# A change to a kernel

A Trainium2 kernel in Tile for eight cores. Each change is traced through the code before it is run; then its result is given, and at the end why.

## The inputs

From the reference program:

~~~python
D_MODEL = 2048
BATCH = 1
SEQ = 512
DEPTH = 1
D_MIX = D_MODEL
WIDTH_A = D_MIX // 2
WIDTH_B = D_MIX - WIDTH_A
CHUNK = 128
HEADS_A = 8
DH_A = WIDTH_A // HEADS_A
HEADS_B = 16
DH_B = WIDTH_B // HEADS_B
Q_BLOCK = 128
EPS = 1e-6
SPLIT_SIZES = (WIDTH_A, WIDTH_A, WIDTH_A, WIDTH_B, WIDTH_B, WIDTH_B, WIDTH_B, HEADS_B)
D_IN = sum(SPLIT_SIZES)
kernel_name = "hybrid_gmlp_forgetting_attn_block"
_drawn_inputs = setup_float32
def setup_float32(seed: int = 0) -> dict:
    key = jax.random.key(0)
    ks = jax.random.split(key, 16)
    f32 = jnp.float32
    nrm = lambda k, shape: jax.random.normal(k, shape, dtype=f32)
    row_scale = (1.0 / jnp.sqrt(jnp.arange(1, CHUNK + 1, dtype=f32)))[None, None, :, None]
    b_f = jnp.linspace(1.0, 5.0, HEADS_B, dtype=f32)[None, :] + 0.1 * nrm(ks[11], (DEPTH, HEADS_B))
    return {
        "x": nrm(ks[0], (BATCH, SEQ, D_MODEL)),
        "c": nrm(ks[1], (BATCH, D_MODEL)),
        "norm_g": 1.0 + 0.1 * nrm(ks[2], (DEPTH, D_MODEL)),
        "w_ada": nrm(ks[3], (DEPTH, D_MODEL, 3 * D_MODEL)) * D_MODEL ** -0.5,
        "b_ada": 0.01 * nrm(ks[4], (DEPTH, 3 * D_MODEL)),
        "w_in": nrm(ks[5], (DEPTH, D_MODEL, D_IN)) * D_MODEL ** -0.5,
        "ln_v_g": 1.0 + 0.1 * nrm(ks[6], (DEPTH, WIDTH_A)),
        "ln_v_b": 0.01 * nrm(ks[7], (DEPTH, WIDTH_A)),
        "w_s": nrm(ks[8], (DEPTH, HEADS_A, CHUNK, CHUNK)) * row_scale,
        "b_s": 1.0 + 0.1 * nrm(ks[9], (DEPTH, HEADS_A, CHUNK)),
        "b_f": b_f,
        "w_out": nrm(ks[10], (DEPTH, D_MIX, D_MODEL)) * D_MIX ** -0.5,
        "final_g": 1.0 + 0.1 * nrm(ks[12], (D_MODEL,)),
    }
def setup_float32(seed=0):
    import zlib
    import numpy as np
    out = dict(_drawn_inputs(seed))
    spreads = {}
    factors = {'b_ada': 4.974, 'ln_v_b': 8.0}
    for name, (base, spread) in spreads.items():
        noise = np.random.default_rng([zlib.crc32(name.encode()), seed]).standard_normal(out[name].shape)
        drawn = base * np.exp(spread * noise) if base else spread * noise
        out[name] = __import__('jax').numpy.asarray(drawn.astype(out[name].dtype))
    for name, factor in factors.items():
        out[name] = (out[name] * factor).astype(out[name].dtype)
    return out
def setup_inputs():
    return {k: jnp.asarray(v).astype(jnp.bfloat16) for k, v in setup_float32(0).items()}
~~~

## The kernel

This version passes the check below.

~~~python
from contextlib import ExitStack
from concourse import mybir
import concourse.bass as bass
bf = mybir.dt.bfloat16
f32 = mybir.dt.float32
i32 = mybir.dt.int32
ACT = mybir.ActivationFunctionType
ALU = mybir.AluOpType
AX = mybir.AxisListType
ET = mybir.EngineType
PS = bass.MemoryType.PSUM
EPS = 1e-6
NEG = -1.0e30
def input_shard_spec():
    r = ("core_a", "core_b", "hbm")
    return {
        "c": (None, r),
        "w_ada": (None, r, None),
        "ln_v_g": (None, r),
        "ln_v_b": (None, r),
        "w_s": (None, r, None, None),
        "b_s": (None, r, None),
        "b_f": (None, r),
        "w_out": (None, None, r),
        "final_g": (r,),
    }
def kernel(tc, ins, outs):
    nc = tc.nc
    x, c, w_ada, b_ada, w_in = ins["x"], ins["c"], ins["w_ada"], ins["b_ada"], ins["w_in"]
    out = outs[0]
    V, S, T, G, D = nc.vector, nc.scalar, nc.tensor, nc.gpsimd, nc.sync
    dep = lambda a, b: tc.add_manual_dep(
        a.ins, b.ins.name, mybir.DependencyInfo(mybir.DependencyClass.Sync, mybir.DependencyReason.DATA), reason="order")
    with ExitStack() as es:
        sb = es.enter_context(tc.tile_pool(name="sb", bufs=1))
        rot = es.enter_context(tc.tile_pool(name="rot", bufs=2))
        pz = es.enter_context(tc.tile_pool(name="pz", bufs=4, space=PS))
        pq = es.enter_context(tc.tile_pool(name="pq", bufs=2, space=PS))
        pt = es.enter_context(tc.tile_pool(name="pt", bufs=1, space=PS))
        pm = es.enter_context(tc.tile_pool(name="pm", bufs=1, space=PS))
        def t(shape, dt, name):
            return sb.tile(shape, dt, name=name)
        modr = [t([128, 8, 16], f32, f"modr{s}") for s in range(2)]
        xq = [t([128, 4, 8, 64], bf, f"xq{q}") for q in range(4)]
        str_ = t([128, 8, 8], f32, "statr")
        gr = t([128, 8, 2], f32, "gater")
        yr = [t([128, 8, 2, 128], bf, f"yr{i}") for i in range(4)]
        fr = [t([128, 8, 129], f32, f"fr{i}") for i in range(4)]
        ident = t([128, 128], bf, "ident")
        G.memset(ident[:], 0.0)
        G.affine_select(out=ident[:], in_=ident[:], compare_op=ALU.not_equal, fill=1.0, base=0,
                        pattern=[[-1, 128]], channel_multiplier=1)
        eps = t([128, 1], f32, "eps")
        G.memset(eps[:], EPS)
        ones = t([128, 128], f32, "ones")
        G.memset(ones[:], 1.0)
        triu = t([128, 128], f32, "triu")
        G.affine_select(out=triu[:], in_=ones[:], compare_op=ALU.is_ge, fill=0.0, base=0,
                        pattern=[[1, 128]], channel_multiplier=-1)
        mneg = t([128, 128], bf, "mneg")
        G.memset(mneg[:], 0.0)
        G.affine_select(out=mneg[:], in_=mneg[:], compare_op=ALU.is_ge, fill=NEG, base=0,
                        pattern=[[-1, 128]], channel_multiplier=1)
        idf = t([128, 128], f32, "idf")
        G.tensor_copy(out=idf[:], in_=ident[:])
        qa = t([128, 4, 2, 68], bf, "qa")
        ka = t([128, 4, 2, 68], bf, "ka")
        G.memset(qa[:], 1.0)
        scr = t([128, 4], f32, "scr")
        es.enter_context(nc.allow_low_precision(reason="bf16 data path"))
        cc = es.enter_context(tc.collective(
            replica_groups=[list(range(8))],
            shared_outs=[b[:] for b in (*modr, *xq, str_, gr, *yr, *fr)], sems=16))
        sems = list(cc.sems)
        def bcast(o, i, **kw):
            s = sems.pop(0)
            n = cc.remote_dma_broadcast_einops(o, i, remote_sem=s, **kw)
            cc.wait_inc(s, n, acquire=[o])
        es.enter_context(tc.manual_schedule(engines={ET.PE, ET.Activation, ET.DVE, ET.SP}))
        chain = []
        def load(o, i, gate=3):
            d = D.dma_start(out=o, in_=i)
            if len(chain) >= gate:
                dep(d, chain[-gate])
            chain.append(d)
            return d
        pidS = S.partition_id()
        xown = t([64, 2048], bf, "xown")
        S.dma_start(out=xown[:], in_=x[0, bass.ds(pidS * 64, 64), :])
        S.activation(out=scr[:, 0:1], in_=eps[:], func=ACT.Gelu)
        pack = t([66, 128], bf, "pack")
        wada = [t([128, 2, 2, 1024], bf, f"wada{s}") for s in range(2)]
        wadg = t([128, 2, 2048], bf, "wadg")
        ada_src = w_ada[0, :, 0:4096].rearrange("(k p) (g h c) -> p h k g c", p=128, g=2, h=2)
        load(wada[0][:, 0, 0], ada_src[:, 0, 0, 0], 99)
        D.dma_start(out=pack[64:66, :], in_=c[0, :].rearrange("(k p) -> k p", p=128))
        D.dma_start(out=pack[0:48, :], in_=b_ada[0, :].rearrange("(k p) -> k p", p=128))
        D.dma_start(out=pack[48:64, :], in_=ins["norm_g"][0, :].rearrange("(k p) -> k p", p=128))
        load(wada[0][:, 0, 1], ada_src[:, 0, 0, 1], 99)
        load(wada[0][:, 1], ada_src[:, 0, 1], 99)
        pid = D.partition_id()
        w1 = t([128, 16, 386], bf, "w1")
        w2 = t([128, 16, 512], bf, "w2")
        wsrc = w_in[0, :, 0:7168].rearrange("(k p) (g c) -> p k g c", p=128, c=1024)[:, :, :, bass.ds(pid * 128, 128)]
        fsrc = w_in[0, :, bass.ds(pid * 2 + 7168, 2)].rearrange("(k p) c -> p k c", p=128)
        def ld1(k, n):
            for i, g in enumerate((1, 3, 4)):
                load(w1[:, k:k + n, i * 128:(i + 1) * 128], wsrc[:, k:k + n, g])
        def ld2(k, n):
            for i, g in enumerate((0, 2, 5, 6)):
                load(w2[:, k:k + n, i * 128:(i + 1) * 128], wsrc[:, k:k + n, g])
        load(w1[:, :, 384:386], fsrc)
        ld1(0, 4)
        load(wada[1][:, 0], ada_src[:, 1, 0])
        load(wada[1][:, 1], ada_src[:, 1, 1])
        ld1(4, 4)
        ld1(8, 4)
        ld1(12, 4)
        ld2(0, 4)
        ld2(4, 4)
        ld2(8, 4)
        ld2(12, 4)
        bsT = t([128, 1], bf, "bsT")
        lng = t([128, 128], bf, "lng")
        lnb = t([128, 128], bf, "lnb")
        bfb = t([128, 2], bf, "bfb")
        wsn = t([128, 128], bf, "wsn")
        fgb = t([128, 256], bf, "fgb")
        S.dma_start(out=bfb[:], in_=ins["b_f"][0, :].unsqueeze(0).to_broadcast([128, 2]))
        S.dma_start(out=wsn[:], in_=ins["w_s"][0, 0])
        S.dma_start(out=bsT[:], in_=ins["b_s"][0, 0, :].unsqueeze(1))
        bgb = t([128, 256], bf, "bgb")
        wo = t([128, 16, 256], bf, "wo")
        xs = t([128, 4, 256], bf, "xs")
        load(wadg[:], w_ada[0, :, 4096:6144].rearrange("(k p) c -> p k c", p=128))
        load(bgb[:], b_ada[0, bass.ds(pid * 256 + 4096, 256)].unsqueeze(0).to_broadcast([128, 256]))
        load(lng[:], ins["ln_v_g"][0, :].unsqueeze(0).to_broadcast([128, 128]))
        load(lnb[:], ins["ln_v_b"][0, :].unsqueeze(0).to_broadcast([128, 128]))
        load(wo[:, 0:8], ins["w_out"][0, 0:1024].rearrange("(k p) c -> p k c", p=128))
        load(wo[:, 8:16], ins["w_out"][0, 1024:2048].rearrange("(k p) c -> p k c", p=128))
        load(xs[:], x[0, :, bass.ds(pid * 256, 256)].rearrange("(n p) c -> p n c", p=128))
        load(fgb[:], ins["final_g"][:].unsqueeze(0).to_broadcast([128, 256]))
        ps = pt.tile([128, 68], bf, name="t")
        T.transpose(out=ps[:, 0:66], in_=pack[:], identity=ident[0:66, 0:66])
        packT = t([128, 66], f32, "packT")
        V.tensor_copy(out=packT[:], in_=ps[:, 0:66])
        th = t([128, 2], f32, "th")
        ch = t([128, 2], f32, "ch")
        cO = t([128, 2], bf, "cO")
        S.activation(out=th[:], in_=packT[:, 64:66], func=ACT.Tanh, scale=0.5)
        V.tensor_scalar(out=ch[:], in0=packT[:, 64:66], scalar1=0.5, scalar2=None, op0=ALU.mult)
        V.scalar_tensor_tensor(out=cO[:], in0=th[:], scalar=1.0, in1=ch[:], op0=ALU.add, op1=ALU.mult)
        def rsqrt_neg(y, v, p, n, tag):
            h = t([p, n], f32, tag + "h")
            w = t([p, n], f32, tag + "w")
            V.tensor_scalar(out=y.bitcast(i32), in0=v.bitcast(i32), scalar1=1, scalar2=None, op0=ALU.arith_shift_right)
            V.tensor_scalar(out=y.bitcast(i32), in0=y.bitcast(i32), scalar1=-1, scalar2=0x5F3759DF,
                            op0=ALU.mult, op1=ALU.add)
            V.tensor_scalar(out=h[:], in0=v, scalar1=0.5, scalar2=None, op0=ALU.mult)
            for _ in range(3):
                V.tensor_tensor(out=w[:], in0=y, in1=y, op=ALU.mult)
                V.tensor_tensor(out=w[:], in0=w[:], in1=h[:], op=ALU.mult)
                V.scalar_tensor_tensor(out=y, in0=w[:], scalar=-1.5, in1=y, op0=ALU.add, op1=ALU.mult)
        sq = t([64, 2048], bf, "sq")
        ssum = t([64, 2], f32, "ssum")
        S.activation(out=sq[:, 0:1024], in_=xown[:, 0:1024], func=ACT.Square, accum_out=ssum[:, 0:1])
        V.scalar_tensor_tensor(out=sq[:, 1024:2048], in0=xown[:, 1024:2048], scalar=1.0, in1=xown[:, 1024:2048],
                               op0=ALU.mult, op1=ALU.mult, accum_out=ssum[:, 1:2])
        ms_ = t([64, 1], f32, "ms_")
        rst = t([64, 1], f32, "rst")
        V.tensor_tensor(out=ms_[:], in0=ssum[:, 0:1], in1=ssum[:, 1:2], op=ALU.add)
        V.tensor_scalar(out=ms_[:], in0=ms_[:], scalar1=1.0 / 2048, scalar2=EPS, op0=ALU.mult, op1=ALU.add)
        rsqrt_neg(rst[:], ms_[:], 64, 1, "n0")
        xn = t([64, 2048], bf, "xn")
        xnT = t([128, 16, 64], bf, "xnT")
        for q in range(4):
            V.tensor_scalar(out=xn[:, q * 512:(q + 1) * 512], in0=xown[:, q * 512:(q + 1) * 512],
                            scalar1=rst[:], scalar2=-1.0, op0=ALU.mult, op1=ALU.mult)
            ps = pq.tile([128, 4, 64], bf, name="q")
            for k in range(4):
                T.transpose(out=ps[:, k, :], in_=xn[:, (q * 4 + k) * 128:(q * 4 + k + 1) * 128],
                            identity=ident[0:64, 0:64])
            S.copy(out=xnT[:, q * 4:(q + 1) * 4, :], in_=ps[:])
            bcast(xq[q][:], xnT[:, q * 4:(q + 1) * 4, :], repeat="R p k t -> S p k R t")
        hT = t([128, 16, 512], bf, "hT")
        aco = t([128, 16], f32, "aco")
        sco = t([128, 16], f32, "sco")
        def gemv(s):
            gp = pt.tile([128, 16], f32, name="t")
            for g in range(2):
                for j in range(8):
                    col = g * 8 + j
                    for kk in range(2):
                        T.matmul(out=gp[:, col:col + 1], lhsT=wada[s][:, kk, g, j * 128:(j + 1) * 128],
                                 rhs=cO[:, kk:kk + 1], start=(kk == 0), stop=(kk == 1))
            ms = t([128, 16], f32, f"ms{s}")
            S.copy(out=ms[:], in_=gp[:])
            bcast(modr[s][:], ms[:], repeat="R p f -> S p R f")
        def coef(s):
            red = t([128, 16], f32, f"red{s}")
            V.tensor_reduce(out=red[:], in_=modr[s][:].rearrange("p r f -> p f r"), axis=AX.X, op=ALU.add)
            sl = slice(s * 8, s * 8 + 8)
            V.tensor_tensor(out=sco[:, sl], in0=red[:, 0:8], in1=packT[:, s * 8:8 + s * 8], op=ALU.add)
            V.scalar_tensor_tensor(out=aco[:, sl], in0=red[:, 8:16], scalar=1.0, in1=packT[:, 16 + s * 8:24 + s * 8],
                                   op0=ALU.add, op1=ALU.add)
            V.tensor_tensor(out=aco[:, sl], in0=aco[:, sl], in1=packT[:, 48 + s * 8:56 + s * 8], op=ALU.mult)
        def make_h(k):
            V.tensor_scalar(out=hT[:, k, :], in0=xq[k // 4][:, k % 4].rearrange("p r t -> p (r t)"),
                            scalar1=aco[:, k:k + 1], scalar2=sco[:, k:k + 1], op0=ALU.mult, op1=ALU.add)
        gemv(0)
        coef(0)
        for k in range(8):
            make_h(k)
        z1 = [pz.tile([128, 512], f32, name="z") for _ in range(4)]
        def p1(k, n):
            T.matmul(out=z1[n][:, 0:386], lhsT=hT[:, k, n * 128:(n + 1) * 128], rhs=w1[:, k, :],
                     start=(k == 0), stop=(k == 15))
        for k in range(4):
            for n in range(4):
                p1(k, n)
        gemv(1)
        coef(1)
        for k in range(8, 16):
            make_h(k)
        for k in range(4, 12):
            for n in range(4):
                p1(k, n)
        wsT = t([128, 128], bf, "wsT")
        ps = pt.tile([128, 128], bf, name="t")
        T.transpose(out=ps[:], in_=wsn[:], identity=ident[:])
        V.tensor_copy(out=wsT[:], in_=ps[:])
        G.affine_select(out=wsT[:], in_=wsT[:], compare_op=ALU.is_ge, fill=0.0, base=0,
                        pattern=[[1, 128]], channel_multiplier=-1)
        va = t([128, 4, 128], f32, "va")
        vb = t([128, 4, 128], bf, "vb")
        st = t([128, 8], f32, "st")
        vsq = t([128, 128], bf, "vsq")
        fz = t([128, 4, 2], f32, "fz")
        for n in range(4):
            for k in range(12, 16):
                p1(k, n)
            V.tensor_tensor(out=fz[:, n], in0=z1[n][:, 384:386], in1=bfb[:], op=ALU.add)
            S.activation(out=va[:, n], in_=z1[n][:, 0:128], func=ACT.Gelu, accum_out=st[:, n:n + 1])
            V.tensor_scalar(out=qa[:, n, :, 0:64], in0=z1[n][:, 128:256].rearrange("p (h d) -> p h d", h=2),
                            scalar1=0.125, scalar2=None, op0=ALU.mult)
            S.copy(out=ka[:, n, :, 0:64], in_=z1[n][:, 256:384].rearrange("p (h d) -> p h d", h=2))
            V.scalar_tensor_tensor(out=vsq[:], in0=va[:, n], scalar=1.0, in1=va[:, n], op0=ALU.mult, op1=ALU.mult,
                                   accum_out=st[:, 4 + n:5 + n])
        bcast(str_[:], st[:], repeat="R p f -> S p R f")
        z2 = {}
        def p2(k, n):
            if n not in z2:
                z2[n] = pz.tile([128, 512], f32, name="z")
            T.matmul(out=z2[n][:], lhsT=hT[:, k, n * 128:(n + 1) * 128], rhs=w2[:, k, :],
                     start=(k == 0), stop=(k == 15))
        def pair(*ks):
            for k in ks:
                p2(k, 0)
                p2(k, 1)
        fa = t([128, 8], f32, "fa")
        S.activation(out=fa[:], in_=fz[:].rearrange("p n h -> p (n h)"), func=ACT.Softplus, scale=-1.0)
        S.activation(out=scr[:, 1:2], in_=eps[:], func=ACT.Exp)
        qT = t([67, 2, 512], bf, "qT")
        kT = t([67, 2, 512], bf, "kT")
        def tr(src, dst, h, eng):
            ps = pt.tile([128, 512], bf, name="t")
            for n in range(4):
                T.transpose(out=ps[0:67, n * 128:(n + 1) * 128], in_=src[:, n, h, 0:67], identity=ident[:])
            eng(out=dst[:, h, :], in_=ps[0:67, :])
        pair(0, 1, 2)
        tr(qa, qT, 0, V.tensor_copy)
        pair(3)
        tr(qa, qT, 1, V.tensor_copy)
        Fp = pm.tile([128, 512], f32, name="m")
        T.matmul(out=Fp[:, 0:8], lhsT=triu[:], rhs=fa[:], start=True, stop=False, skip_group_check=True)
        for m in range(3):
            T.matmul(out=Fp[:, 2 * m + 2:8], lhsT=ones[:],
                     rhs=fa[:, 2 * m:2 * m + 2].unsqueeze(1).to_broadcast([128, 3 - m, 2]),
                     start=False, stop=(m == 2), skip_group_check=True)
        nF = t([128, 4, 2], f32, "nF")
        Fv = Fp[:, 0:8].rearrange("p (n h) -> p n h", h=2)
        V.tensor_copy(out=ka[:, :, :, 64], in_=Fv)
        V.tensor_tensor(out=nF[:], in0=Fv, in1=ka[:, :, :, 64], op=ALU.subtract)
        V.tensor_copy(out=ka[:, :, :, 65], in_=nF[:])
        V.tensor_tensor(out=ka[:, :, :, 66], in0=nF[:], in1=ka[:, :, :, 65], op=ALU.subtract)
        pair(4)
        tr(ka, kT, 0, V.tensor_copy)
        pair(5)
        tr(ka, kT, 1, S.copy)
        PT = {}
        rs = {}
        Pt = {}
        def score(n, h):
            L = (n + 1) * 128
            sp = pq.tile([128, 512], f32, name="q")
            T.matmul(out=sp[:, 0:L], lhsT=qT[:, h, n * 128:L], rhs=kT[:, h, 0:L], start=True, stop=False,
                     skip_group_check=True)
            T.matmul(out=sp[:, n * 128:L], lhsT=ident[:], rhs=mneg[:], start=False, stop=True,
                     skip_group_check=True)
            nm = rot.tile([128, 1], f32, name="nm")
            V.tensor_reduce(out=nm[:], in_=sp[:, 0:L], axis=AX.X, op=ALU.max, negate=True)
            P = Pt[n, h] = rot.tile([128, 512], bf, name="P")
            r = rs[n, h] = t([128, 1], f32, f"rs{n}{h}")
            S.activation(out=P[:, 0:L], in_=sp[:, 0:L], func=ACT.Exp, bias=nm[:], accum_out=r[:])
        def ptr(n, h):
            L = (n + 1) * 128
            P, r = Pt[n, h], rs[n, h]
            ptp = pt.tile([128, 512], bf, name="t")
            for m in range(n + 1):
                T.transpose(out=ptp[:, m * 128:(m + 1) * 128], in_=P[:, m * 128:(m + 1) * 128], identity=ident[:])
            p = PT[n, h] = t([128, 512], bf, f"PT{n}{h}")
            (S.copy if h else V.tensor_copy)(out=p[:, 0:L], in_=ptp[:, 0:L])
            V.reciprocal(out=r[:], in_=r[:])
        units = [(n, h) for n in range(4) for h in range(2)]
        pair(6)
        score(*units[0])
        for i in range(1, 8):
            pair(6 + i)
            score(*units[i])
            ptr(*units[i - 1])
        pair(14)
        ptr(*units[7])
        pair(15)
        S.activation(out=scr[:, 2:3], in_=eps[:], func=ACT.Gelu)
        sr = t([128, 8], f32, "sr")
        mu = t([128, 4], f32, "mu")
        var = t([128, 4], f32, "var")
        rv = t([128, 4], f32, "rv")
        vl = t([128, 4, 128], bf, "vl")
        V.tensor_reduce(out=sr[:], in_=str_[:].rearrange("p r f -> p f r"), axis=AX.X, op=ALU.add)
        V.tensor_scalar(out=mu[:], in0=sr[:, 0:4], scalar1=1.0 / 1024, scalar2=None, op0=ALU.mult)
        V.tensor_tensor(out=var[:], in0=mu[:], in1=mu[:], op=ALU.mult)
        V.scalar_tensor_tensor(out=var[:], in0=sr[:, 4:8], scalar=1.0 / 1024, in1=var[:], op0=ALU.mult, op1=ALU.subtract)
        V.tensor_scalar(out=var[:], in0=var[:], scalar1=0.0, scalar2=EPS, op0=ALU.max, op1=ALU.add)
        rsqrt_neg(rv[:], var[:], 128, 4, "n1")
        V.tensor_scalar(out=rv[:], in0=rv[:], scalar1=-1.0, scalar2=None, op0=ALU.mult)
        for n in range(4):
            V.tensor_scalar(out=va[:, n], in0=va[:, n], scalar1=mu[:, n:n + 1], scalar2=rv[:, n:n + 1],
                            op0=ALU.subtract, op1=ALU.mult)
        G.tensor_tensor(out=va[:], in0=va[:], in1=lng[:].unsqueeze(1).to_broadcast([128, 4, 128]), op=ALU.mult)
        G.tensor_tensor(out=vl[:], in0=va[:], in1=lnb[:].unsqueeze(1).to_broadcast([128, 4, 128]), op=ALU.add)
        bs2 = t([128, 1], f32, "bs2")
        V.tensor_copy(out=bs2[:], in_=bsT[:])
        mx = t([128, 512], f32, "mx")
        ob = t([128, 4, 128], f32, "ob")
        yT = [t([128, 2, 128], bf, f"yT{n}") for n in range(4)]
        ys = [t([128, 256], bf, f"y{n}") for n in range(4)]
        sgs = {}
        def ev(n):
            z = z2[n]
            V.tensor_copy(out=vb[:, n], in_=z[:, 256:384])
            tg = rot.tile([128, 2, 128], f32, name="tg")
            gu = t([128, 128], f32, f"gu{n}")
            sg = t([128, 2, 128], f32, f"sg{n}")
            zz = z[:].rearrange("p (g c) -> p g c", c=128)[:, 1:4:2]
            S.activation(out=tg[:], in_=zz, func=ACT.Tanh, scale=0.5)
            S.activation(out=gu[:], in_=z[:, 0:128], func=ACT.Gelu)
            V.scalar_tensor_tensor(out=sg[:], in0=tg[:], scalar=1.0, in1=zz, op0=ALU.add, op1=ALU.mult)
            sgs[n] = (gu, sg)
        def ya(n):
            gu, sg = sgs[n]
            V.tensor_tensor(out=gu[:], in0=gu[:], in1=mx[:, n * 128:(n + 1) * 128], op=ALU.mult)
            V.tensor_tensor(out=ys[n][:, 0:128], in0=gu[:], in1=sg[:, 0], op=ALU.mult)
        def pv(n):
            o = pm.tile([128, 512], f32, name="m")
            for h in range(2):
                for m in range(n + 1):
                    T.matmul(out=o[:, h * 64:(h + 1) * 64], lhsT=PT[n, h][:, m * 128:(m + 1) * 128],
                             rhs=vb[:, m, h * 64:(h + 1) * 64], start=(m == 0), stop=(m == n))
            for h in range(2):
                V.tensor_scalar(out=ob[:, n, h * 64:(h + 1) * 64], in0=o[:, h * 64:(h + 1) * 64],
                                scalar1=rs[n, h][:], scalar2=0.5, op0=ALU.mult, op1=ALU.mult)
            V.tensor_tensor(out=ys[n][:, 128:256], in0=ob[:, n], in1=sgs[n][1][:, 1], op=ALU.mult)
        def ytr(n):
            ps = pt.tile([128, 256], bf, name="t")
            for a in range(2):
                T.transpose(out=ps[:, a * 128:(a + 1) * 128], in_=ys[n][:, a * 128:(a + 1) * 128], identity=ident[:])
            V.tensor_copy(out=yT[n][:], in_=ps[:].rearrange("p (a t) -> p a t", a=2))
            bcast(yr[n][:], yT[n][:], repeat="R p a t -> S p R a t")
        ev(0)
        ev(1)
        for k in range(3):
            p2(k, 2)
        mp = pq.tile([128, 512], f32, name="q")
        for n in range(4):
            T.matmul(out=mp[:, n * 128:(n + 1) * 128], lhsT=wsT[:], rhs=vl[:, n], start=True, stop=True)
        V.tensor_scalar(out=mx[:], in0=mp[:], scalar1=bs2[:], scalar2=0.5, op0=ALU.add, op1=ALU.mult)
        ya(0)
        for k in range(3, 6):
            p2(k, 2)
        pv(0)
        ya(1)
        for k in range(6, 9):
            p2(k, 2)
        pv(1)
        ytr(0)
        for k in range(9, 13):
            p2(k, 2)
        ytr(1)
        for k in range(13, 16):
            p2(k, 2)
        ev(2)
        ya(2)
        gp = pt.tile([128, 16], f32, name="t")
        for j in range(16):
            for kk in range(2):
                T.matmul(out=gp[:, j:j + 1], lhsT=wadg[:, kk, j * 128:(j + 1) * 128],
                         rhs=cO[:, kk:kk + 1], start=(kk == 0), stop=(kk == 1))
        gms = t([128, 16], f32, "gms")
        S.copy(out=gms[:], in_=gp[:])
        bcast(gr[:], gms[:], rearrange="R p (S j) -> S p R j")
        for k in range(0, 4):
            p2(k, 3)
        pv(2)
        for k in range(4, 8):
            p2(k, 3)
        ytr(2)
        gsum = t([128, 2], f32, "gsum")
        V.tensor_reduce(out=gsum[:], in_=gr[:].rearrange("p r f -> p f r"), axis=AX.X, op=ALU.add)
        dg = t([128, 2, 128], f32, "dg")
        for j in range(2):
            V.tensor_scalar(out=dg[:, j], in0=idf[:], scalar1=gsum[:, j:j + 1], scalar2=None, op0=ALU.mult)
        for k in range(8, 12):
            p2(k, 3)
        grow = pm.tile([128, 512], f32, name="m")
        for j in range(2):
            T.matmul(out=grow[:, j * 128:(j + 1) * 128], lhsT=ones[:], rhs=dg[:, j], start=True, stop=True)
        gate = t([128, 256], f32, "gate")
        V.tensor_tensor(out=gate[:], in0=grow[:, 0:256], in1=bgb[:], op=ALU.add)
        wog = t([128, 16, 256], bf, "wog")
        for k in range(12, 16):
            p2(k, 3)
        ev(3)
        for i in range(0, 16, 4):
            (V if i < 8 else G).tensor_tensor(out=wog[:, i:i + 4], in0=wo[:, i:i + 4],
                                              in1=gate[:].unsqueeze(1).to_broadcast([128, 4, 256]), op=ALU.mult)
        ya(3)
        S.activation(out=scr[:, 3:4], in_=eps[:], func=ACT.Sqrt)
        ops = {}
        def oproj(n, js):
            if n not in ops:
                ops[n] = pz.tile([128, 512], f32, name="z")
            for j in js:
                T.matmul(out=ops[n][:, 0:256], lhsT=yr[n][:, j % 8, j // 8, :], rhs=wog[:, j, :], start=(j == 0), stop=False)
            if js[-1] == 15:
                T.matmul(out=ops[n][:, 0:256], lhsT=ident[:], rhs=xs[:, n], start=False, stop=True)
        def oev(n):
            op = ops[n]
            snd = rot.tile([128, 129], f32, name="snd")
            junk = rot.tile([128, 256], f32, name="junk")
            S.activation(out=junk[:], in_=op[:, 0:256], func=ACT.Square, accum_out=snd[:, 128:129])
            V.tensor_tensor(out=snd[:, 0:128].bitcast(bf), in0=op[:, 0:256], in1=fgb[:], op=ALU.mult)
            bcast(fr[n][:], snd[:], repeat="R p f -> S p R f")
        def fin(n):
            sst = rot.tile([128, 1], f32, name="sst")
            V.tensor_reduce(out=sst[:], in_=fr[n][:, :, 128:129].rearrange("p r f -> p (r f)"), axis=AX.X, op=ALU.add)
            S.activation(out=sst[:], in_=sst[:], func=ACT.Sqrt, scale=1.0 / 2048, bias=eps[:])
            V.reciprocal(out=sst[:], in_=sst[:])
            o = rot.tile([128, 8, 256], bf, name="o")
            V.tensor_scalar(out=o[:], in0=fr[n][:, :, 0:128].bitcast(bf), scalar1=sst[:], scalar2=None, op0=ALU.mult)
            D.dma_start(out=out[0, n * 128:(n + 1) * 128, :], in_=o[:].rearrange("p r c -> p (r c)"))
        oproj(0, range(0, 4))
        pv(3)
        oproj(0, range(4, 8))
        ytr(3)
        oproj(0, range(8, 16))
        oev(0)
        oproj(1, range(16))
        oev(1)
        fin(0)
        oproj(2, range(16))
        oev(2)
        fin(1)
        oproj(3, range(16))
        oev(3)
        fin(2)
        fin(3)
~~~

## The check

Each version is built for the chip and then run in the instruction-level simulator with its race detector on. The run must end, and the outputs must be finite and agree with the reference within bounds. A version can fail by a data race, a semaphore race, a deadlock, NaN or inf, wrong values, a read of memory that it has not written, or a refusal by the build. The simulator fills memory that was never written with NaN and refuses most reads of bytes that still belong to an earlier tile. Tile gives a tile its slot at its first write; tiles of one tag take their slots in the order in which the code first writes them, while other ready work may be reordered; a deadlock over slots is found when the kernel is built.

## Change 1, to the kernel above

~~~diff
--- before.py
+++ after.py
@@ -34,13 +34,14 @@
     with ExitStack() as es:
         sb = es.enter_context(tc.tile_pool(name="sb", bufs=1))
         rot = es.enter_context(tc.tile_pool(name="rot", bufs=2))
+        rot3 = es.enter_context(tc.tile_pool(name="rot3", bufs=3))
         pz = es.enter_context(tc.tile_pool(name="pz", bufs=4, space=PS))
         pq = es.enter_context(tc.tile_pool(name="pq", bufs=2, space=PS))
         pt = es.enter_context(tc.tile_pool(name="pt", bufs=1, space=PS))
         pm = es.enter_context(tc.tile_pool(name="pm", bufs=1, space=PS))
         def t(shape, dt, name):
             return sb.tile(shape, dt, name=name)
-        modr = [t([128, 8, 16], f32, f"modr{s}") for s in range(2)]
+        modr = [t([128, 9, 16], f32, f"modr{s}") for s in range(2)]
         xq = [t([128, 4, 8, 64], bf, f"xq{q}") for q in range(4)]
         str_ = t([128, 8, 8], f32, "statr")
         gr = t([128, 8, 2], f32, "gater")
@@ -63,14 +64,14 @@
                         pattern=[[-1, 128]], channel_multiplier=1)
         idf = t([128, 128], f32, "idf")
         G.tensor_copy(out=idf[:], in_=ident[:])
-        qa = t([128, 4, 2, 68], bf, "qa")
-        ka = t([128, 4, 2, 68], bf, "ka")
-        G.memset(qa[:], 1.0)
+        qka = t([128, 4, 2, 2, 68], bf, "qka")
+        qa, ka = qka[:, :, 0], qka[:, :, 1]
+        G.memset(qa, 8.0)
         scr = t([128, 4], f32, "scr")
         es.enter_context(nc.allow_low_precision(reason="bf16 data path"))
         cc = es.enter_context(tc.collective(
             replica_groups=[list(range(8))],
-            shared_outs=[b[:] for b in (*modr, *xq, str_, gr, *yr, *fr)], sems=16))
+            shared_outs=[*[b[:, 0:8] for b in modr]] + [b[:] for b in (*xq, str_, gr, *yr, *fr)], sems=16))
         sems = list(cc.sems)
         def bcast(o, i, **kw):
             s = sems.pop(0)
@@ -84,21 +85,27 @@
                 dep(d, chain[-gate])
             chain.append(d)
             return d
-        pidS = S.partition_id()
+        pid = D.partition_id()
         xown = t([64, 2048], bf, "xown")
-        S.dma_start(out=xown[:], in_=x[0, bass.ds(pidS * 64, 64), :])
-        S.activation(out=scr[:, 0:1], in_=eps[:], func=ACT.Gelu)
-        pack = t([66, 128], bf, "pack")
+        D.dma_start(out=xown[:], in_=x[0, bass.ds(pid * 64, 64), :])
+        cc2 = t([128, 2], bf, "cc2")
+        pack = t([64, 128], bf, "pack")
         wada = [t([128, 2, 2, 1024], bf, f"wada{s}") for s in range(2)]
         wadg = t([128, 2, 2048], bf, "wadg")
         ada_src = w_ada[0, :, 0:4096].rearrange("(k p) (g h c) -> p h k g c", p=128, g=2, h=2)
-        load(wada[0][:, 0, 0], ada_src[:, 0, 0, 0], 99)
-        D.dma_start(out=pack[64:66, :], in_=c[0, :].rearrange("(k p) -> k p", p=128))
+        S.dma_start(out=wada[0][:, 0, 0], in_=ada_src[:, 0, 0, 0])
+        S.dma_start(out=cc2[:], in_=c[0, :].rearrange("(k p) -> p k", p=128))
+        S.dma_start(out=wada[0][:, 0, 1], in_=ada_src[:, 0, 0, 1])
+        S.activation(out=scr[:, 0:1], in_=eps[:], func=ACT.Gelu)
+        load(wada[0][:, 1], ada_src[:, 0, 1])
         D.dma_start(out=pack[0:48, :], in_=b_ada[0, :].rearrange("(k p) -> k p", p=128))
         D.dma_start(out=pack[48:64, :], in_=ins["norm_g"][0, :].rearrange("(k p) -> k p", p=128))
-        load(wada[0][:, 0, 1], ada_src[:, 0, 0, 1], 99)
-        load(wada[0][:, 1], ada_src[:, 0, 1], 99)
-        pid = D.partition_id()
+        bsT = t([128, 1], bf, "bsT")
+        lng = t([128, 128], bf, "lng")
+        lnb = t([128, 128], bf, "lnb")
+        bfb = t([128, 2], bf, "bfb")
+        wsn = t([128, 128], bf, "wsn")
+        fgb = t([128, 256], bf, "fgb")
         w1 = t([128, 16, 386], bf, "w1")
         w2 = t([128, 16, 512], bf, "w2")
         wsrc = w_in[0, :, 0:7168].rearrange("(k p) (g c) -> p k g c", p=128, c=1024)[:, :, :, bass.ds(pid * 128, 128)]
@@ -113,78 +120,68 @@
         ld1(0, 4)
         load(wada[1][:, 0], ada_src[:, 1, 0])
         load(wada[1][:, 1], ada_src[:, 1, 1])
+        load(bfb[:], ins["b_f"][0, :].unsqueeze(0).to_broadcast([128, 2]))
         ld1(4, 4)
         ld1(8, 4)
+        load(wsn[:], ins["w_s"][0, 0])
+        load(bsT[:], ins["b_s"][0, 0, :].unsqueeze(1))
         ld1(12, 4)
         ld2(0, 4)
         ld2(4, 4)
         ld2(8, 4)
         ld2(12, 4)
-        bsT = t([128, 1], bf, "bsT")
-        lng = t([128, 128], bf, "lng")
-        lnb = t([128, 128], bf, "lnb")
-        bfb = t([128, 2], bf, "bfb")
-        wsn = t([128, 128], bf, "wsn")
-        fgb = t([128, 256], bf, "fgb")
-        S.dma_start(out=bfb[:], in_=ins["b_f"][0, :].unsqueeze(0).to_broadcast([128, 2]))
-        S.dma_start(out=wsn[:], in_=ins["w_s"][0, 0])
-        S.dma_start(out=bsT[:], in_=ins["b_s"][0, 0, :].unsqueeze(1))
         bgb = t([128, 256], bf, "bgb")
         wo = t([128, 16, 256], bf, "wo")
         xs = t([128, 4, 256], bf, "xs")
-        load(wadg[:], w_ada[0, :, 4096:6144].rearrange("(k p) c -> p k c", p=128))
         load(bgb[:], b_ada[0, bass.ds(pid * 256 + 4096, 256)].unsqueeze(0).to_broadcast([128, 256]))
         load(lng[:], ins["ln_v_g"][0, :].unsqueeze(0).to_broadcast([128, 128]))
         load(lnb[:], ins["ln_v_b"][0, :].unsqueeze(0).to_broadcast([128, 128]))
+        load(wadg[:], w_ada[0, :, 4096:6144].rearrange("(k p) c -> p k c", p=128))
         load(wo[:, 0:8], ins["w_out"][0, 0:1024].rearrange("(k p) c -> p k c", p=128))
         load(wo[:, 8:16], ins["w_out"][0, 1024:2048].rearrange("(k p) c -> p k c", p=128))
         load(xs[:], x[0, :, bass.ds(pid * 256, 256)].rearrange("(n p) c -> p n c", p=128))
         load(fgb[:], ins["final_g"][:].unsqueeze(0).to_broadcast([128, 256]))
-        ps = pt.tile([128, 68], bf, name="t")
-        T.transpose(out=ps[:, 0:66], in_=pack[:], identity=ident[0:66, 0:66])
-        packT = t([128, 66], f32, "packT")
-        V.tensor_copy(out=packT[:], in_=ps[:, 0:66])
         th = t([128, 2], f32, "th")
         ch = t([128, 2], f32, "ch")
         cO = t([128, 2], bf, "cO")
-        S.activation(out=th[:], in_=packT[:, 64:66], func=ACT.Tanh, scale=0.5)
-        V.tensor_scalar(out=ch[:], in0=packT[:, 64:66], scalar1=0.5, scalar2=None, op0=ALU.mult)
+        S.activation(out=th[:], in_=cc2[:], func=ACT.Tanh, scale=0.5)
+        V.tensor_scalar(out=ch[:], in0=cc2[:], scalar1=0.5, scalar2=None, op0=ALU.mult)
         V.scalar_tensor_tensor(out=cO[:], in0=th[:], scalar=1.0, in1=ch[:], op0=ALU.add, op1=ALU.mult)
-        def rsqrt_neg(y, v, p, n, tag):
-            h = t([p, n], f32, tag + "h")
-            w = t([p, n], f32, tag + "w")
-            V.tensor_scalar(out=y.bitcast(i32), in0=v.bitcast(i32), scalar1=1, scalar2=None, op0=ALU.arith_shift_right)
-            V.tensor_scalar(out=y.bitcast(i32), in0=y.bitcast(i32), scalar1=-1, scalar2=0x5F3759DF,
-                            op0=ALU.mult, op1=ALU.add)
-            V.tensor_scalar(out=h[:], in0=v, scalar1=0.5, scalar2=None, op0=ALU.mult)
-            for _ in range(3):
-                V.tensor_tensor(out=w[:], in0=y, in1=y, op=ALU.mult)
-                V.tensor_tensor(out=w[:], in0=w[:], in1=h[:], op=ALU.mult)
-                V.scalar_tensor_tensor(out=y, in0=w[:], scalar=-1.5, in1=y, op0=ALU.add, op1=ALU.mult)
-        sq = t([64, 2048], bf, "sq")
+        S.activation(out=scr[:, 1:2], in_=eps[:], func=ACT.Sqrt)
+        xn = t([64, 2048], bf, "xn")
+        sq = xn
         ssum = t([64, 2], f32, "ssum")
-        S.activation(out=sq[:, 0:1024], in_=xown[:, 0:1024], func=ACT.Square, accum_out=ssum[:, 0:1])
-        V.scalar_tensor_tensor(out=sq[:, 1024:2048], in0=xown[:, 1024:2048], scalar=1.0, in1=xown[:, 1024:2048],
+        rst = t([64, 1], f32, "rst")
+        h0 = 1088
+        S.activation(out=sq[:, 0:h0], in_=xown[:, 0:h0], func=ACT.Square, accum_out=ssum[:, 0:1])
+        V.scalar_tensor_tensor(out=sq[:, h0:2048], in0=xown[:, h0:2048], scalar=1.0, in1=xown[:, h0:2048],
                                op0=ALU.mult, op1=ALU.mult, accum_out=ssum[:, 1:2])
-        ms_ = t([64, 1], f32, "ms_")
-        rst = t([64, 1], f32, "rst")
-        V.tensor_tensor(out=ms_[:], in0=ssum[:, 0:1], in1=ssum[:, 1:2], op=ALU.add)
-        V.tensor_scalar(out=ms_[:], in0=ms_[:], scalar1=1.0 / 2048, scalar2=EPS, op0=ALU.mult, op1=ALU.add)
-        rsqrt_neg(rst[:], ms_[:], 64, 1, "n0")
-        xn = t([64, 2048], bf, "xn")
+        V.tensor_scalar(out=ssum[:, 1:2], in0=ssum[:, 1:2], scalar1=1.0 / 2048, scalar2=EPS, op0=ALU.mult, op1=ALU.add)
+        S.activation(out=rst[:], in_=ssum[:, 0:1], func=ACT.Sqrt, scale=1.0 / 2048, bias=ssum[:, 1:2])
+        V.reciprocal(out=rst[:], in_=rst[:])
+        packT = t([128, 64], f32, "packT")
+        ps = pt.tile([128, 64], bf, name="t")
+        T.transpose(out=ps[:], in_=pack[:], identity=ident[0:64, 0:64])
+        S.copy(out=packT[:], in_=ps[:])
         xnT = t([128, 16, 64], bf, "xnT")
-        for q in range(4):
+        def own(q):
             V.tensor_scalar(out=xn[:, q * 512:(q + 1) * 512], in0=xown[:, q * 512:(q + 1) * 512],
-                            scalar1=rst[:], scalar2=-1.0, op0=ALU.mult, op1=ALU.mult)
-            ps = pq.tile([128, 4, 64], bf, name="q")
+                            scalar1=rst[:], scalar2=None, op0=ALU.mult)
+            pp = pq.tile([128, 4, 64], bf, name="q")
             for k in range(4):
-                T.transpose(out=ps[:, k, :], in_=xn[:, (q * 4 + k) * 128:(q * 4 + k + 1) * 128],
+                T.transpose(out=pp[:, k, :], in_=xn[:, (q * 4 + k) * 128:(q * 4 + k + 1) * 128],
                             identity=ident[0:64, 0:64])
-            S.copy(out=xnT[:, q * 4:(q + 1) * 4, :], in_=ps[:])
+            return pp
+        def own2(q, pp):
+            V.tensor_tensor(out=xnT[:, q * 4:(q + 1) * 4, :], in0=pp[:],
+                            in1=packT[:, 48 + q * 4:52 + q * 4].unsqueeze(2).to_broadcast([128, 4, 64]), op=ALU.mult)
             bcast(xq[q][:], xnT[:, q * 4:(q + 1) * 4, :], repeat="R p k t -> S p k R t")
         hT = t([128, 16, 512], bf, "hT")
-        aco = t([128, 16], f32, "aco")
-        sco = t([128, 16], f32, "sco")
+        asc = t([128, 2, 16], f32, "asc")
+        for s in range(2):
+            G.tensor_copy(out=modr[s][:, 8, 0:8], in_=packT[:, s * 8:8 + s * 8])
+            G.tensor_scalar(out=modr[s][:, 8, 8:16], in0=packT[:, 16 + s * 8:24 + s * 8], scalar1=1.0, scalar2=None,
+                            op0=ALU.add)
         def gemv(s):
             gp = pt.tile([128, 16], f32, name="t")
             for g in range(2):
@@ -195,19 +192,21 @@
                                  rhs=cO[:, kk:kk + 1], start=(kk == 0), stop=(kk == 1))
             ms = t([128, 16], f32, f"ms{s}")
             S.copy(out=ms[:], in_=gp[:])
-            bcast(modr[s][:], ms[:], repeat="R p f -> S p R f")
+            bcast(modr[s][:, 0:8], ms[:], repeat="R p f -> S p R f")
         def coef(s):
-            red = t([128, 16], f32, f"red{s}")
-            V.tensor_reduce(out=red[:], in_=modr[s][:].rearrange("p r f -> p f r"), axis=AX.X, op=ALU.add)
-            sl = slice(s * 8, s * 8 + 8)
-            V.tensor_tensor(out=sco[:, sl], in0=red[:, 0:8], in1=packT[:, s * 8:8 + s * 8], op=ALU.add)
-            V.scalar_tensor_tensor(out=aco[:, sl], in0=red[:, 8:16], scalar=1.0, in1=packT[:, 16 + s * 8:24 + s * 8],
-                                   op0=ALU.add, op1=ALU.add)
-            V.tensor_tensor(out=aco[:, sl], in0=aco[:, sl], in1=packT[:, 48 + s * 8:56 + s * 8], op=ALU.mult)
+            V.tensor_reduce(out=asc[:, s], in_=modr[s][:].rearrange("p r f -> p f r"), axis=AX.X, op=ALU.add)
         def make_h(k):
             V.tensor_scalar(out=hT[:, k, :], in0=xq[k // 4][:, k % 4].rearrange("p r t -> p (r t)"),
-                            scalar1=aco[:, k:k + 1], scalar2=sco[:, k:k + 1], op0=ALU.mult, op1=ALU.add)
+                            scalar1=asc[:, k // 8, 8 + k % 8:9 + k % 8], scalar2=asc[:, k // 8, k % 8:k % 8 + 1], op0=ALU.mult, op1=ALU.add)
         gemv(0)
+        p0 = own(0)
+        own2(0, p0)
+        p1_ = own(1)
+        own2(1, p1_)
+        p2_ = own(2)
+        own2(2, p2_)
+        p3_ = own(3)
+        own2(3, p3_)
         coef(0)
         for k in range(8):
             make_h(k)
@@ -236,16 +235,15 @@
         st = t([128, 8], f32, "st")
         vsq = t([128, 128], bf, "vsq")
         fz = t([128, 4, 2], f32, "fz")
+        S.activation(out=scr[:, 0:1], in_=eps[:], func=ACT.Gelu)
         for n in range(4):
             for k in range(12, 16):
                 p1(k, n)
             V.tensor_tensor(out=fz[:, n], in0=z1[n][:, 384:386], in1=bfb[:], op=ALU.add)
             S.activation(out=va[:, n], in_=z1[n][:, 0:128], func=ACT.Gelu, accum_out=st[:, n:n + 1])
-            V.tensor_scalar(out=qa[:, n, :, 0:64], in0=z1[n][:, 128:256].rearrange("p (h d) -> p h d", h=2),
-                            scalar1=0.125, scalar2=None, op0=ALU.mult)
-            S.copy(out=ka[:, n, :, 0:64], in_=z1[n][:, 256:384].rearrange("p (h d) -> p h d", h=2))
-            V.scalar_tensor_tensor(out=vsq[:], in0=va[:, n], scalar=1.0, in1=va[:, n], op0=ALU.mult, op1=ALU.mult,
-                                   accum_out=st[:, 4 + n:5 + n])
+            V.tensor_copy(out=qka[:, n, :, :, 0:64],
+                          in_=z1[n][:, 128:384].rearrange("p (g h d) -> p g h d", g=2, h=2))
+            S.activation(out=vsq[:], in_=va[:, n], func=ACT.Square, accum_out=st[:, 4 + n:5 + n])
         bcast(str_[:], st[:], repeat="R p f -> S p R f")
         z2 = {}
         def p2(k, n):
@@ -262,15 +260,18 @@
         S.activation(out=scr[:, 1:2], in_=eps[:], func=ACT.Exp)
         qT = t([67, 2, 512], bf, "qT")
         kT = t([67, 2, 512], bf, "kT")
-        def tr(src, dst, h, eng):
+        def tr(src, h):
             ps = pt.tile([128, 512], bf, name="t")
             for n in range(4):
                 T.transpose(out=ps[0:67, n * 128:(n + 1) * 128], in_=src[:, n, h, 0:67], identity=ident[:])
-            eng(out=dst[:, h, :], in_=ps[0:67, :])
+            if src is qa:
+                V.tensor_scalar(out=qT[:, h, :], in0=ps[0:67, :], scalar1=0.125, scalar2=None, op0=ALU.mult)
+            else:
+                (S.copy if h else V.tensor_copy)(out=kT[:, h, :], in_=ps[0:67, :])
         pair(0, 1, 2)
-        tr(qa, qT, 0, V.tensor_copy)
+        tr(qa, 0)
         pair(3)
-        tr(qa, qT, 1, V.tensor_copy)
+        tr(qa, 1)
         Fp = pm.tile([128, 512], f32, name="m")
         T.matmul(out=Fp[:, 0:8], lhsT=triu[:], rhs=fa[:], start=True, stop=False, skip_group_check=True)
         for m in range(3):
@@ -284,9 +285,9 @@
         V.tensor_copy(out=ka[:, :, :, 65], in_=nF[:])
         V.tensor_tensor(out=ka[:, :, :, 66], in0=nF[:], in1=ka[:, :, :, 65], op=ALU.subtract)
         pair(4)
-        tr(ka, kT, 0, V.tensor_copy)
+        tr(ka, 0)
         pair(5)
-        tr(ka, kT, 1, S.copy)
+        tr(ka, 1)
         PT = {}
         rs = {}
         Pt = {}
@@ -297,9 +298,9 @@
                      skip_group_check=True)
             T.matmul(out=sp[:, n * 128:L], lhsT=ident[:], rhs=mneg[:], start=False, stop=True,
                      skip_group_check=True)
-            nm = rot.tile([128, 1], f32, name="nm")
+            nm = t([128, 1], f32, f"nm{n}{h}")
             V.tensor_reduce(out=nm[:], in_=sp[:, 0:L], axis=AX.X, op=ALU.max, negate=True)
-            P = Pt[n, h] = rot.tile([128, 512], bf, name="P")
+            P = Pt[n, h] = rot3.tile([128, 512], bf, name="P")
             r = rs[n, h] = t([128, 1], f32, f"rs{n}{h}")
             S.activation(out=P[:, 0:L], in_=sp[:, 0:L], func=ACT.Exp, bias=nm[:], accum_out=r[:])
         def ptr(n, h):
@@ -311,34 +312,53 @@
             p = PT[n, h] = t([128, 512], bf, f"PT{n}{h}")
             (S.copy if h else V.tensor_copy)(out=p[:, 0:L], in_=ptp[:, 0:L])
             V.reciprocal(out=r[:], in_=r[:])
+        sr = t([128, 8], f32, "sr")
+        mu = t([128, 4], f32, "mu")
+        var = t([128, 4], f32, "var")
+        rv = t([128, 4], f32, "rv")
+        hv = t([128, 4], f32, "hv")
+        wv = t([128, 4], f32, "wv")
+        vl = t([128, 4, 128], bf, "vl")
+        def ln_a():
+            V.tensor_reduce(out=sr[:], in_=str_[:].rearrange("p r f -> p f r"), axis=AX.X, op=ALU.add)
+            G.tensor_scalar(out=mu[:], in0=sr[:, 0:4], scalar1=1.0 / 1024, scalar2=None, op0=ALU.mult)
+            G.tensor_tensor(out=var[:], in0=mu[:], in1=mu[:], op=ALU.mult)
+            G.tensor_scalar(out=hv[:], in0=sr[:, 4:8], scalar1=1.0 / 1024, scalar2=None, op0=ALU.mult)
+            G.tensor_tensor(out=var[:], in0=hv[:], in1=var[:], op=ALU.subtract)
+            G.tensor_scalar(out=var[:], in0=var[:], scalar1=0.0, scalar2=EPS, op0=ALU.max, op1=ALU.add)
+        def ln_b():
+            V.tensor_scalar(out=rv[:].bitcast(i32), in0=var[:].bitcast(i32), scalar1=1, scalar2=None,
+                            op0=ALU.arith_shift_right)
+            V.tensor_scalar(out=rv[:].bitcast(i32), in0=rv[:].bitcast(i32), scalar1=-1, scalar2=0x5F3759DF,
+                            op0=ALU.mult, op1=ALU.add)
+            G.tensor_scalar(out=hv[:], in0=var[:], scalar1=-0.5, scalar2=None, op0=ALU.mult)
+            for _ in range(3):
+                G.tensor_tensor(out=wv[:], in0=rv[:], in1=rv[:], op=ALU.mult)
+                G.tensor_tensor(out=wv[:], in0=wv[:], in1=hv[:], op=ALU.mult)
+                G.tensor_scalar(out=wv[:], in0=wv[:], scalar1=1.5, scalar2=None, op0=ALU.add)
+                G.tensor_tensor(out=rv[:], in0=rv[:], in1=wv[:], op=ALU.mult)
+            for n in range(4):
+                G.tensor_scalar(out=va[:, n], in0=va[:, n], scalar1=mu[:, n:n + 1], scalar2=rv[:, n:n + 1],
+                                op0=ALU.subtract, op1=ALU.mult)
+            G.tensor_tensor(out=va[:], in0=va[:], in1=lng[:].unsqueeze(1).to_broadcast([128, 4, 128]), op=ALU.mult)
+            G.tensor_tensor(out=vl[:], in0=va[:], in1=lnb[:].unsqueeze(1).to_broadcast([128, 4, 128]), op=ALU.add)
         units = [(n, h) for n in range(4) for h in range(2)]
+        score(*units[0])
+        ln_a()
         pair(6)
-        score(*units[0])
-        for i in range(1, 8):
-            pair(6 + i)
+        score(*units[1])
+        for i in range(2, 8):
+            pair(5 + i)
             score(*units[i])
-            ptr(*units[i - 1])
+            ptr(*units[i - 2])
+            if i == 4:
+                ln_b()
+        pair(13)
+        ptr(*units[6])
         pair(14)
         ptr(*units[7])
         pair(15)
         S.activation(out=scr[:, 2:3], in_=eps[:], func=ACT.Gelu)
-        sr = t([128, 8], f32, "sr")
-        mu = t([128, 4], f32, "mu")
-        var = t([128, 4], f32, "var")
-        rv = t([128, 4], f32, "rv")
-        vl = t([128, 4, 128], bf, "vl")
-        V.tensor_reduce(out=sr[:], in_=str_[:].rearrange("p r f -> p f r"), axis=AX.X, op=ALU.add)
-        V.tensor_scalar(out=mu[:], in0=sr[:, 0:4], scalar1=1.0 / 1024, scalar2=None, op0=ALU.mult)
-        V.tensor_tensor(out=var[:], in0=mu[:], in1=mu[:], op=ALU.mult)
-        V.scalar_tensor_tensor(out=var[:], in0=sr[:, 4:8], scalar=1.0 / 1024, in1=var[:], op0=ALU.mult, op1=ALU.subtract)
-        V.tensor_scalar(out=var[:], in0=var[:], scalar1=0.0, scalar2=EPS, op0=ALU.max, op1=ALU.add)
-        rsqrt_neg(rv[:], var[:], 128, 4, "n1")
-        V.tensor_scalar(out=rv[:], in0=rv[:], scalar1=-1.0, scalar2=None, op0=ALU.mult)
-        for n in range(4):
-            V.tensor_scalar(out=va[:, n], in0=va[:, n], scalar1=mu[:, n:n + 1], scalar2=rv[:, n:n + 1],
-                            op0=ALU.subtract, op1=ALU.mult)
-        G.tensor_tensor(out=va[:], in0=va[:], in1=lng[:].unsqueeze(1).to_broadcast([128, 4, 128]), op=ALU.mult)
-        G.tensor_tensor(out=vl[:], in0=va[:], in1=lnb[:].unsqueeze(1).to_broadcast([128, 4, 128]), op=ALU.add)
         bs2 = t([128, 1], f32, "bs2")
         V.tensor_copy(out=bs2[:], in_=bsT[:])
         mx = t([128, 512], f32, "mx")
@@ -385,22 +405,6 @@
         for n in range(4):
             T.matmul(out=mp[:, n * 128:(n + 1) * 128], lhsT=wsT[:], rhs=vl[:, n], start=True, stop=True)
         V.tensor_scalar(out=mx[:], in0=mp[:], scalar1=bs2[:], scalar2=0.5, op0=ALU.add, op1=ALU.mult)
-        ya(0)
-        for k in range(3, 6):
-            p2(k, 2)
-        pv(0)
-        ya(1)
-        for k in range(6, 9):
-            p2(k, 2)
-        pv(1)
-        ytr(0)
-        for k in range(9, 13):
-            p2(k, 2)
-        ytr(1)
-        for k in range(13, 16):
-            p2(k, 2)
-        ev(2)
-        ya(2)
         gp = pt.tile([128, 16], f32, name="t")
         for j in range(16):
             for kk in range(2):
@@ -409,31 +413,51 @@
         gms = t([128, 16], f32, "gms")
         S.copy(out=gms[:], in_=gp[:])
         bcast(gr[:], gms[:], rearrange="R p (S j) -> S p R j")
-        for k in range(0, 4):
-            p2(k, 3)
-        pv(2)
-        for k in range(4, 8):
-            p2(k, 3)
-        ytr(2)
+        ya(0)
+        for k in range(3, 5):
+            p2(k, 2)
+        pv(0)
+        ya(1)
+        for k in range(5, 7):
+            p2(k, 2)
+        pv(1)
+        for k in range(7, 9):
+            p2(k, 2)
+        ytr(0)
+        for k in range(9, 12):
+            p2(k, 2)
+        ytr(1)
         gsum = t([128, 2], f32, "gsum")
         V.tensor_reduce(out=gsum[:], in_=gr[:].rearrange("p r f -> p f r"), axis=AX.X, op=ALU.add)
         dg = t([128, 2, 128], f32, "dg")
         for j in range(2):
             V.tensor_scalar(out=dg[:, j], in0=idf[:], scalar1=gsum[:, j:j + 1], scalar2=None, op0=ALU.mult)
-        for k in range(8, 12):
-            p2(k, 3)
+        for k in range(12, 16):
+            p2(k, 2)
         grow = pm.tile([128, 512], f32, name="m")
         for j in range(2):
             T.matmul(out=grow[:, j * 128:(j + 1) * 128], lhsT=ones[:], rhs=dg[:, j], start=True, stop=True)
         gate = t([128, 256], f32, "gate")
         V.tensor_tensor(out=gate[:], in0=grow[:, 0:256], in1=bgb[:], op=ALU.add)
-        wog = t([128, 16, 256], bf, "wog")
-        for k in range(12, 16):
+        wog = wo
+        def wmul(e, i, n):
+            e.tensor_tensor(out=wog[:, i:i + n], in0=wo[:, i:i + n],
+                            in1=gate[:].unsqueeze(1).to_broadcast([128, n, 256]), op=ALU.mult)
+        ev(2)
+        ya(2)
+        for k in range(0, 5):
+            p2(k, 3)
+        pv(2)
+        for i in range(0, 8, 2):
+            wmul(G, 8 + i, 2)
+        for k in range(5, 9):
+            p2(k, 3)
+        ytr(2)
+        for i in range(0, 8, 2):
+            wmul(V, i, 2)
+        for k in range(9, 16):
             p2(k, 3)
         ev(3)
-        for i in range(0, 16, 4):
-            (V if i < 8 else G).tensor_tensor(out=wog[:, i:i + 4], in0=wo[:, i:i + 4],
-                                              in1=gate[:].unsqueeze(1).to_broadcast([128, 4, 256]), op=ALU.mult)
         ya(3)
         S.activation(out=scr[:, 3:4], in_=eps[:], func=ACT.Sqrt)
         ops = {}
@@ -459,11 +483,10 @@
             o = rot.tile([128, 8, 256], bf, name="o")
             V.tensor_scalar(out=o[:], in0=fr[n][:, :, 0:128].bitcast(bf), scalar1=sst[:], scalar2=None, op0=ALU.mult)
             D.dma_start(out=out[0, n * 128:(n + 1) * 128, :], in_=o[:].rearrange("p r c -> p (r c)"))
-        oproj(0, range(0, 4))
+        oproj(0, range(0, 8))
         pv(3)
-        oproj(0, range(4, 8))
+        oproj(0, range(8, 16))
         ytr(3)
-        oproj(0, range(8, 16))
         oev(0)
         oproj(1, range(16))
         oev(1)
~~~

### Trace

1. Hunks in order.
 - Pools: `rot3` (bufs=3) added; `modr` grows to `[128, 9, 16]`.
 - `qa`, `ka` become views of one tile `qka`; memset value 8.0; `shared_outs` names `b[:, 0:8]` of `modr`.
 - Loads: `xown` moves to SP with `pid`; `c` goes to `cc2`; `pack` has 64 rows; the first `wada` pieces move to the ACT queue; small loads join the chain.
 - Norm: `sq = xn`, Sqrt plus reciprocal replaces the integer rsqrt; `norm_g` is folded into `xnT`; `asc` replaces `aco`/`sco`; `gemv(0)` precedes the `xq` broadcasts.
 - Evacuation of `z1`: one copy for q and k, Square on ACT; the 0.125 moves into `tr`.
 - Attention: `P` has three slots, `ptr` lags by two; `ln_a`/`ln_b` run mostly on GpSimd.
 - Tail: the gate broadcast is earlier, `wog = wo` in place through `wmul`, `ev(2)` later, `oproj(0)` regrouped.

2. Row 8 of `modr`. Who writes it before `tensor_reduce` over nine rows? `G.tensor_copy(out=modr[s][:, 8, 0:8], ...)` writes f 0..7 and `G.tensor_scalar(out=modr[s][:, 8, 8:16], ...)` writes f 8..15, both before `coef(s)` in code. Peers write only `modr[s][:, 0:8]`, 512 bytes per partition, and row 8 is the next 64 bytes, so the byte ranges are disjoint. The reduce reads both, so it depends on the GpSimd writes and on the acquired `o`. How the collective treats a slice in `shared_outs` is not printed; the slice is a plain contiguous free range in each partition.

3. Coefficients. For s=0, `asc[:, 0, 0:8]` is the shift sum plus `packT` 0..7; `asc[:, 0, 8:16]` is the scale sum plus `packT` 16..23 plus 1. For s=1 the columns are 8..15 and 24..31. `make_h(k)` with k=0 reads `asc[:, 0, 8:9]` and `[0:1]`; k=7 reads 15 and 7; k=15 reads `asc[:, 1, 15]` and `asc[:, 1, 7]`. `norm_g` left `coef`; `own2` multiplies by `packT[:, 48 + q*4:52 + q*4]`, which for q=3 is 60..63, the last columns. Thus h = xn·g·(1+scale)+shift as before, with one more bf16 rounding.

4. Row norm. Is the sign right after dropping `scalar2=-1.0`? `ssum[:, 1:2]` becomes sum1/2048+EPS and is the bias; ACT forms sqrt(sum0/2048 + bias); the reciprocal is positive. The old code made a negative root and flipped it, so the two agree. The halves 0:1088 and 1088:2048 cover 2048. `sq = xn` makes ACT and VectorE write junk into `xn`, and `own(0)` later overwrites 0:512. That is a write after a write on one tracked tile, ordered by Tile.

5. `cc2`. `c[0, :].rearrange("(k p) -> p k", p=128)` has a last dim of two elements 128 apart. The Trainium skill, on the DMA page, says a strided last dim lowers to one descriptor per element: 256 in total, far under 65,535 per engine. It is slow rather than wrong. Whether the builder wants a permission for it is not shown. The values match: partition p, column k holds c[k·128+p], as the old transpose gave.

6. Loads. `pack` rows 0..47 and 48..63 are written before the transpose with `ident[0:64, 0:64]`. `wada[0]` gets [0,0] and [0,1] from ACT and [1] from SP, so all four blocks are written. `pid` is taken on SP and used only in SP descriptors; no remaining line names `pidS`. `bfb`, `wsn`, `bsT` are each loaded once, before the code that reads them.

7. `qka`. The copy takes z1 columns 128:384 as (g h d) into `qka[:, n, :, :, 0:64]`: g=0 is q, g=1 is k. Columns 64..66 of q hold 8.0; `tr` reads 0:67 and scales by 0.125, giving exactly 1.0 and q/8. The k view was never memset: columns 0..63 come from the copy and 64, 65, 66 from the three VectorE writes before `tr(ka, 0)`. Column 67 is not read. `src is qa` compares the same Python object that is passed, so the q branch is taken. Both PSUM tiles in `tr` are bf16 read by VectorE or ACT, which is legal.

8. PSUM tags. `t` with one slot: pack, gp, gp, wsT, four `tr`, eight `ptr`, gate gp, four `ytr`. Each is evacuated by an engine instruction in code before the next first write. `q` with two slots: four `pp`, eight `sp`, `mp`. `pp` of q=2 needs `own2(0)`'s read, already issued on VectorE. `m`: Fp, pv(0), pv(1), grow, pv(2), pv(3), where grow is read by `gate` before pv(2). `z`: z1 takes four slots, z2 four, ops four; z2[2] and z2[3] follow z1[2], z1[3], and ops[0] follows z2[0], last read in `ev(0)`. No waiter precedes its releaser.

9. `P` slots. score(0), score(1), then i=2: score(2), ptr(0). i=3: score(3) takes the slot of 0, already transposed. i=7: score(7) takes the slot of 4, whose `ptr` came at i=6. After the loop come ptr(6), ptr(7). `pair` runs 6, then 7..12, 13, 14, 15: each k from 0 to 15 once.

10. Layer norm. Could GpSimd and VectorE wait on each other? VectorE reduces `sr`; GpSimd makes `var`; VectorE shifts `rv` in `ln_b`; GpSimd does the rest; PE's `mp` needs `vl`. Every arrow points forward in code. GpSimd is outside the manually scheduled engines, but its operands carry dependencies. Arithmetic: `hv` = -0.5·var, `wv` = y²·hv+1.5, y·wv is a Newton step with a positive root, so no final negation is needed. `hv` is reused only after `var` has consumed it. All operands are SBUF fp32, so GpSimd never touches PSUM.

11. Gate. `wmul(G, 8 + i, 2)` covers 8..15 and `wmul(V, i, 2)` covers 0..7, each exactly once and in place on equal indices. VectorE's in-place hazard in 2-port mode needs a single source; this is `tensor_tensor` with identical in and out positions. `gate` is SBUF, written before both. `oproj(0)` reads `wog` afterwards, tracked on `wo`.

12. Tail. `ev(2)` precedes `ya(2)` and pv(2), which reads `vb` 0..2; `ev(3)` precedes pv(3). `oproj(0, range(0, 8))` ends at 7 and adds no residual; `range(8, 16)` ends at 15 and adds `xs`. pv(3) in between uses the `m` bank, not the `z` bank. `oproj(0)` needs only `yr[0]`, sent in `ytr(0)`.

13. Semaphores. Pops: modr 0, four xq, modr 1, str, gr, four yr, four fr, which is 16 of 16, each used once and in the same order on every core. A core's wait for peers always follows its own matching send.

14. Weighing. No failure was met. The riskiest new access is local row 8 beside remote rows 0..7 of `modr`, closed by `b[:, 0:8]` and the disjoint bytes. The strided `cc2` load and the sliced `shared_outs` leave some builder risk. The forecast is a pass.

Verdict before the run: it passes the check (chance of passing: 77 in 100).

### Result

The version passed the check.

## Why change 1 passed

A near version read memory that it had not written, or went out of bounds:

~~~text
concourse.bass_interp.WorkerFailure: Worker process crashed during simulation: 1 (exit code 1), 2 (exit code 1), 3 (exit code 1), 4 (exit code 1), 5 (exit code 1), 6 (exit code 1), 7 (exit code 1), 8 (exit code 1)
Worker 1 raised RuntimeError: Attempt to read data for sbuf tensor packT_241 (id: 53) accessed memory that's uninitialized
(The other workers' errors are in this exception's `raised`, and on stderr.)
~~~

From that version to this one:

~~~diff
--- before.py
+++ after.py
@@ -163,4 +163,5 @@
         ps = pt.tile([128, 64], bf, name="t")
         T.transpose(out=ps[:], in_=pack[:], identity=ident[0:64, 0:64])
+        S.copy(out=packT[:], in_=ps[:])
         xnT = t([128, 16, 64], bf, "xnT")
         def own(q):
@@ -200,5 +201,4 @@
         gemv(0)
         p0 = own(0)
-        V.tensor_copy(out=packT[:], in_=ps[:])
         own2(0, p0)
         p1_ = own(1)
~~~

The place where this could most easily break is `packT`, which gained readers ahead of `coef(0)` in the code. The change adds `G.tensor_copy(out=modr[s][:, 8, 0:8], in_=packT[:, s * 8:8 + s * 8])` and `G.tensor_scalar(out=modr[s][:, 8, 8:16], in0=packT[:, 16 + s * 8:24 + s * 8], ...)`, traced before `gemv(0)`, and `own2`, which multiplies by `packT[:, 48 + q * 4:52 + q * 4]`. The line that keeps them right is `S.copy(out=packT[:], in_=ps[:])`, directly after the transpose and ahead of every reader in code.

Tile derives dependencies from the accesses traced so far, so a read traced before the write gets no read-after-write edge on it. The near version wrote `packT` with `V.tensor_copy(out=packT[:], in_=ps[:])` after `p0 = own(0)`. That still precedes `own2(0, p0)` but follows the GpSimd copies, so those GpSimd instructions, the only reads of `packT` traced ahead of its write, are the ones that can find `packT_241` uninitialized; the message itself names the tensor, not the instruction. The rule comes from the Tile description's access history, and the message confirms the effect.

The other halves also hold: remote writes are confined to `modr[s][:, 0:8]`, and row 8 is filled before `coef(s)` reduces nine rows.

On a chip. No chip run of this version is shown, and a pass in the simulator leaves that open.

The trace in hindsight. The forecast was right. Step 2 decided it for row 8, yet it named the writers of row 8 and not the writer of `packT` that feeds them. Step 6 stopped at the `pack` rows, and `S.copy(out=packT[:], in_=ps[:])` is quoted nowhere, so the order that the near version broke was not examined; step 14 put the risk beside it, on the remote rows. Step 12 is false: "`oproj(0)` needs only `yr[0]`" omits `wog` and, for `range(8, 16)`, `xs` and `ident`; step 11 itself has it read `wog`. Step 10 is false in one clause: "All operands are SBUF fp32" overlooks `lng`, `lnb` and `vl`, which are bf16; that GpSimd stays off PSUM rests only on all of them being in SBUF. The pass settles the doubts left in steps 2 and 5, that the sliced `shared_outs` and the strided `cc2` load are accepted by the build.

To carry over. When a change adds early readers of a tile, on another engine or inside a helper, find the tile's write in code order and check that it is traced before the first of them.
